# A change to a kernel

A Trainium2 kernel in raw Bass for eight cores. Each change is traced through the code before it is run; then its result is given, and at the end why.

## The inputs

From the reference program:

~~~python
D_MODEL = 1024
BATCH = 8
SEQ = 2048
DEPTH = 1
DEC_BATCH = 128
DEC_SEQ = 8
PAST_LEN = 16384
MIX_WIDTH = D_MODEL
SGU_WIDTH = MIX_WIDTH // 2
SGU_GROUPS = 8
SGU_GROUP_DIM = SGU_WIDTH // SGU_GROUPS
SGU_CHUNK = 128
RET_WIDTH = MIX_WIDTH - SGU_WIDTH
RET_HEADS = 4
RET_DK = RET_WIDTH // RET_HEADS
RET_DV = RET_WIDTH // RET_HEADS
RET_CHUNK = 128
ROPE_THETA = 10000.0
PLE_DIM = 256
RMS_EPS = 1e-6
LN_EPS = 1e-5
IN_WIDTH = 3 * SGU_WIDTH + RET_HEADS * (2 * RET_DK + 2 * RET_DV)
def setup_inputs(seed: int = 0) -> dict:
    key = jax.random.key(seed)
    ks = jax.random.split(key, 16)
    f32 = jnp.float32
    nrm = lambda k, shape, s: jax.random.normal(k, shape, f32) * s
    return {
        "x_prompt": nrm(ks[0], (BATCH, SEQ, D_MODEL), 1.0),
        "x_sample": nrm(ks[1], (DEC_BATCH, DEC_SEQ, D_MODEL), 1.0),
        "state_ret": nrm(ks[2], (DEPTH, DEC_BATCH, RET_HEADS, RET_DK, RET_DV), 0.5),
        "p_prompt": nrm(ks[3], (DEPTH, BATCH, SEQ, PLE_DIM), 1.0),
        "p_sample": nrm(ks[4], (DEPTH, DEC_BATCH, DEC_SEQ, PLE_DIM), 1.0),
        "w_in": nrm(ks[5], (DEPTH, D_MODEL, IN_WIDTH), D_MODEL ** -0.5),
        "w_out": nrm(ks[6], (DEPTH, MIX_WIDTH, D_MODEL), MIX_WIDTH ** -0.5),
        "norm_pre": 1.0 + nrm(ks[7], (DEPTH, D_MODEL), 0.05),
        "norm_post": 1.0 + nrm(ks[8], (DEPTH, D_MODEL), 0.05),
        "sgu_w": nrm(ks[9], (DEPTH, SGU_GROUPS, SGU_CHUNK, SGU_CHUNK), SGU_CHUNK ** -0.5),
        "sgu_b": 1.0 + nrm(ks[10], (DEPTH, SGU_GROUPS, SGU_CHUNK), 0.1),
        "sgu_ln": 1.0 + nrm(ks[11], (DEPTH, SGU_WIDTH), 0.05),
        "ret_gn": 1.0 + nrm(ks[12], (DEPTH, RET_HEADS * RET_DV), 0.05),
        "w_ple_proj": nrm(ks[13], (DEPTH, PLE_DIM, D_MODEL), PLE_DIM ** -0.5),
        "w_ple_gate": nrm(ks[14], (DEPTH, D_MODEL, D_MODEL), D_MODEL ** -0.5),
    }
~~~

## The kernel

This version passes the check below. Parts that the changes do not touch are left out, as marked.

~~~python
import numpy as np
from contextlib import ExitStack
import concourse.bass as bass
import concourse.mybir as mybir
from concourse.bass_utils import run_bass_kernel_spmd
F32 = mybir.dt.float32
BF16 = mybir.dt.bfloat16
ALU = mybir.AluOpType
AF = mybir.ActivationFunctionType
NCORES = 8
D = 1024
SEQ = 2048
# ... lines 13 to 19 left out
NSLOT = 4
# ... lines 21 to 74 left out
PLAIN_NAMES = [("wout", k) for k in range(4, 8)] + [("wple", k) for k in range(2)] + ["wsTs", "x4"]
# ... lines 76 to 85 left out
def build_program():
# ... lines 87 to 103 left out
    wsT_d = din("wsT", [128, 8, 128])
    wsTs_d = din("wsTs", [128, 8, 128])
# ... lines 106 to 113 left out
    with st:
# ... lines 115 to 126 left out
        dd = sb("dd", [128, 4, 128])
# ... lines 128 to 132 left out
        identb = sb("identb", [128, 128], BF16)
        wsT = sb("wsTb", [128, 8, 128], BF16)
        wsTs = sb("wsTsb", [128, 8, 128], BF16)
        mhalf = sb("mhalf", [128, 4])
        X = [sb("x%d" % i, [128, D]) for i in range(NSLOT)]
        A = [sb("xt%d" % i, [128, 8, 128], BF16) for i in range(NSLOT)]
        QK = [sb("qk%d" % i, [128, 8, 128], BF16) for i in range(NSLOT)]
        VX = [sb("vx%d" % i, [128, 512], BF16) for i in range(NSLOT)]
        KRB = [sb("kr%d" % i, [128, 512], BF16) for i in range(NSLOT)]
        SUB = [sb("su%d" % i, [128, 512]) for i in range(NSLOT)]
        PT = [sb("pt%d" % i, [128, 2, 128], BF16) for i in range(NSLOT)]
        RP = [sb("rope%d" % i, [128, 256]) for i in range(NSLOT)]
        QR = [sb("qr%d" % i, [128, 512], BF16) for i in range(NSLOT)]
        VB = [sb("vb%d" % i, [128, 512], BF16) for i in range(2)]
        VH = [sb("vh%d" % i, [128, 512], BF16) for i in range(2)]
        SC = [sb("sc%d" % i, [128, 4, 128], BF16) for i in range(2)]
        TMP = [sb("tmp%d" % i, [128, 512]) for i in range(6)]
        BA = [sb("ba%d" % i, [128, 1024]) for i in range(2)]
        Sst = sb("Sst", [128, 4, 128])
        Sbf = [sb("Sbf%d" % i, [128, 4, 128], BF16) for i in range(2)]
        stat = [sb("stat%d" % i, [128, 64]) for i in range(NSLOT)]
        ZZ = psum("z", [128, 1024])
# ... lines 155 to 166 stand in the diff
        d_y = [st.enter_context(nc.semaphore("d_y%d" % i)) for i in range(NSLOT)]
        d_st = [st.enter_context(nc.semaphore("d_st%d" % i)) for i in range(5)]
        d_wo = [st.enter_context(nc.semaphore("d_wo%d" % i)) for i in range(2)]
        d_wg = [st.enter_context(nc.semaphore("d_wg%d" % i)) for i in range(4)]
        d_sb = [st.enter_context(nc.semaphore("d_sb%d" % i)) for i in range(4)]
        d_ss = [st.enter_context(nc.semaphore("d_ss%d" % i)) for i in range(5)]
        d_c = sems("dma", "ld_ident ld_cf ld_gT ld_gln ld_gn ld_bT ld_gpost ld_p st_v st_sp st_yt0 st_yt1")
        def cfs(name):
            o, w = CF[name]
            return cf[:, o:o + w]
        def h4(ap):
            return ap.rearrange("p (h n) -> p h n", h=4)
        def flat(ap):
            return ap.rearrange("p k n -> p (k n)")
        stg = [stage[:, i * 1024:(i + 1) * 1024] for i in range(4)] + [xst[:], BA[0][:], BA[1][:]]
        stb = stage[:].bitcast(BF16)
        S0f = [stage[:, i * 512:(i + 1) * 512] for i in range(3)] + [SUB[2][:], SUB[3][:]]
        S0B_AT = [11, 12, 13, 14, 15, 2, 3, 4, 5, None, 0, 1, 6, 7, 8, 9]
        S0b = [SUB[2][:].bitcast(BF16)[:, 0:512] if j is None else stb[:, j * 512:(j + 1) * 512] for j in S0B_AT]
# ... lines 186 to 189 left out
        def sl(pos):
            return pos % NSLOT
# ... lines 192 to 194 left out
        def gb(i):
            return GG[:, i * 512:(i + 1) * 512]
        def kr_of(pos):
            return KRS if pos == SPOS else KRB[sl(pos)][:]
        def su_of(pos):
            return SUB[pos if pos < 4 else pos % 2][:]
# ... lines 201 to 224 left out
        def ms(pos):
            return sc_(pos, 1, 2)
        def rstd(pos):
            return sc_(pos, 2, 3)
        def rms(pos):
            return sc_(pos, 3, 4)
        def e2(pos):
            return sc_(pos, 4, 8)
        def gve(pos):
            return sc_(pos, 8, 12)
        def grs(pos):
# ... lines 236 to 238 left out
        def ms2(pos):
            return sc_(pos, 17, 18)
        def rstd2(pos):
            return sc_(pos, 18, 19)
        def mv(pos):
            return sc_(pos, 25, 27)
        def ve(pos):
            return sc_(pos, 27, 28)
        def rs(pos):
            return sc_(pos, 28, 29)
        def x_count(pos):
            return 16 * (pos // NSLOT + 1)
# ... lines 251 to 259 left out
        def sp_program(e):
            wd, wa = dve_s["wd"], act_s["wa"]
            def free_slot(name):
# ... lines 263 to 266 left out
                if was == "wsT":
                    e.wait_ge(dve_s["wsT"], 1)
                elif was[0] == "w":
                    e.wait_ge(wd, W_AT[was[1:]])
                    e.wait_ge(wa, W_AT[was[1:]])
                else:
                    e.wait_ge(wd if was[1] % 2 == 0 else wa, PLAIN_AT[was])
# ... lines 274 to 282 left out
            def x_load(pos):
                if pos >= NSLOT:
                    e.wait_ge(d_y[sl(pos)], x_count(pos - NSLOT))
                e.dma_start(out=X[sl(pos)][:], in_=x_d[TILE[pos]]).then_inc(d_x[sl(pos)], 16)
            def rope_load(pos):
                if pos >= NSLOT:
                    e.wait_ge(dve_s["rotk"], pos - NSLOT + 1)
                e.dma_start(out=RP[sl(pos)][:], in_=rope_d[TILE[pos]]).then_inc(d_rp[sl(pos)], 16)
            def xT_load(pos):
                if pos == 4:
                    e.wait_ge(wd, W_AT[SLOT_LIST[4][-1][1:]])
                    e.wait_ge(wa, W_AT[SLOT_LIST[4][-1][1:]])
                else:
                    e.wait_ge(pool_s["xt"], pos - 4)
                e.dma_start(out=xst[:], in_=xT_d[TILE[pos]]).then_inc(d_stg[4], 16)
            def p_load(pos):
                if pos > 0:
                    e.wait_ge(pool_s["pt"], pos)
                e.dma_start(out=pst[:], in_=pT_d[TILE[pos]]).then_inc(d_c["ld_p"], 16)
            def y_store(pos):
                e.wait_ge(dve_s["y"], pos + 1)
                dst = ys if pos == SPOS else yp[TILE[pos] * 128:(TILE[pos] + 1) * 128, :]
                e.dma_start(out=dst, in_=X[sl(pos)][:]).then_inc(d_y[sl(pos)], 16)
            def state_load(f):
# ... lines 307 to 309 left out
                if f == 19:
                    e.wait_ge(dve_s["mixa"], 4)
# ... lines 312 to 316 left out
            def state_store(b):
                i = (16 + b) % 5
                e.wait_ge(dve_s["s1"], b + 1)
                gi, h = b // 4, b % 4
                e.dma_start(out=ss_out[4 * gi:4 * gi + 4, h].rearrange("b d e -> d b e"), in_=h4(S0f[i])).then_inc(d_ss[i], 16)
            e.dma_start(out=cf[:, 0:128], in_=cf_d[:, 0:128]).then_inc(d_c["ld_ident"], 16)
            x_load(0)
            e.dma_start(out=gT[:], in_=gT_d).then_inc(d_c["ld_gT"], 16)
# ... lines 325 to 333 left out
            e.dma_start(out=cf[:, 128:CF_W], in_=cf_d[:, 128:CF_W]).then_inc(d_c["ld_cf"], 16)
# ... lines 335 to 338 left out
            e.dma_start(out=gln[:], in_=gvec_d[:, 1024:1536]).then_inc(d_c["ld_gln"], 16)
# ... lines 340 to 344 left out
            plain("wsT", wsT_d.rearrange("p g n -> p (g n)"))
            e.dma_start(out=gn[:], in_=gn_d).then_inc(d_c["ld_gn"], 16)
            e.dma_start(out=bT[:], in_=bT_d).then_inc(d_c["ld_bT"], 16)
# ... lines 348 to 356 left out
            e.dma_start(out=gpost[:], in_=gvec_d[:, 0:1024]).then_inc(d_c["ld_gpost"], 16)
# ... lines 358 to 362 left out
            plain("wsTs", wsTs_d.rearrange("p g n -> p (g n)"))
# ... lines 364 to 374 left out
            for pos in range(5, NPOS):
# ... lines 376 to 378 left out
                if pos == SPOS + 1:
                    e.wait_ge(dve_s["svn"], SPOS + 2)
                    e.dma_start(out=v_out, in_=tsv(SPOS)[:]).then_inc(d_c["st_v"], 16)
# ... lines 382 to 401 left out
            e.wait_ge(dve_s["S"], prompt_tiles(NCH))
            e.dma_start(out=sp_out.rearrange("h d e -> d h e"), in_=Sst[:]).then_inc(d_c["st_sp"], 16)
            y_store(NCH - 1)
            dst = yp[TILE[NCH] * 128:(TILE[NCH] + 1) * 128, :]
            for m in range(2):
                e.wait_ge(dve_s["ty"], m + 1)
                e.dma_start(out=dst[:, m * 512:(m + 1) * 512], in_=X[sl(NCH)][:, m * 512:(m + 1) * 512]).then_inc(d_c["st_yt%d" % m], 16)
            for i in range(NSLOT):
                e.wait_ge(d_y[i], 16 * len([p for p in range(NCH) if sl(p) == i]))
            for i in range(5):
                e.wait_ge(d_ss[i], 16 * len([b for b in range(16) if (16 + b) % 5 == i]))
            e.wait_ge(d_c["st_v"], 16)
            e.wait_ge(d_c["st_sp"], 16)
            e.wait_ge(d_c["st_yt0"], 16)
            e.wait_ge(d_c["st_yt1"], 16)
        def pe_program(e):
            wd, wa = dve_s["wd"], act_s["wa"]
            z_done = {nb: pe_s[Z_DONE[nb]] for nb in Z_DONE}
            z_free = {SU: act_s["su"], SV: act_s["sv"], SG: act_s["sg"], ZQ: dve_s["rotq"], ZK: dve_s["rotk"],
# ... lines 421 to 435 stand in the diff
                    if pos < 4:
                        e.wait_ge(dve_s["xtd"], pos + 1)
                        e.wait_ge(act_s["xta"], pos + 1)
                    else:
                        e.wait_ge(pool_s["xt"], pos - 3)
                i = Z_AT[pos, nb]
                if i >= 2:
                    p2, n2 = Z_ORDER[i - 2]
                    e.wait_ge(z_free[n2], p2 + 1)
                for k in range(8):
                    if pos == 0 and k % 2 == 0:
                        e.wait_ge(wd, W_AT[nb, k // 2])
                        e.wait_ge(wa, W_AT[nb, k // 2])
                    m = e.matmul(out=zb(pos, nb), lhsT=A[sl(pos)][:, k, :], rhs=win[:, k, nb * 512:(nb + 1) * 512], start=(k == 0), stop=(k == 7))
                m.then_inc(z_done[nb], 1)
            def qktr(pos):
                if pos >= 1:
                    e.wait_ge(pool_s["qr"], pos + 1)
                else:
                    e.wait_ge(dve_s["ident"], 1)
                    e.wait_ge(pool_s["qr"], 1)
                e.wait_ge(pool_s["kr"], pos + 1)
                for h in range(4):
                    e.transpose(out=PTv[:, h, :], in_=qr_of(pos)[:, h * 128:(h + 1) * 128], identity=identb[:])
                for h in range(4):
                    m = e.transpose(out=PTv[:, 4 + h, :], in_=kr_of(pos)[:, h * 128:(h + 1) * 128], identity=identb[:])
                m.then_inc(pe_s["qkt"], 1)
            def scores(pos):
# ... lines 464 to 467 left out
                m.then_inc(pe_s["sc"], 1)
            def uu(pos):
                e.wait_ge(pool_s["vh"], pos + 1)
                g = h4(gb(3))
                kr = KRB[sl(pos)]
                for h in range(4):
                    m = e.matmul(out=g[:, h, :], lhsT=kr[:, h * 128:(h + 1) * 128], rhs=VH[pos % 2][:, h * 128:(h + 1) * 128], start=True, stop=True)
                m.then_inc(pe_s["u"], 1)
            def oo(pos):
                t = TILE[pos]
                e.wait_ge(dve_s["sc"], pos + 1)
# ... lines 479 to 486 left out
            def sgu(pos):
                e.wait_ge(pool_s["vx7"], 1) if pos == SPOS else e.wait_ge(dve_s["vx"], pos + 1 if pos < SPOS else pos)
                if pos == 0:
                    e.wait_ge(dve_s["wsT"], 1)
                if pos == SPOS:
                    e.wait_ge(dve_s["wsTs"], 1)
                ps = gb(2)
                ws = wsTs if pos == SPOS else wsT
# ... lines 495 to 497 left out
            def mixtr(pos):
                e.wait_ge(dve_s["mixa"], pos + 1)
                e.wait_ge(pool_s["mixb"], pos + 1)
                for h in range(4):
                    e.transpose(out=PTv[:, h, :], in_=VX[sl(pos)][:, h * 128:(h + 1) * 128], identity=identb[:])
                for h in range(4):
                    m = e.transpose(out=PTv[:, 4 + h, :], in_=KRB[sl(pos)][:, h * 128:(h + 1) * 128], identity=identb[:])
                m.then_inc(pe_s["mxt"], 1)
            def out_half(pos, n):
                if n == 0:
                    e.wait_ge(act_s["mx"], pos + 1)
                for k in range(8):
                    if pos == 0 and n == 0:
                        if k >= 4:
                            e.wait_ge(wd if k % 2 == 0 else wa, PLAIN_AT["wout", k])
                        elif k % 2 == 0:
                            e.wait_ge(d_wo[k // 2], 16)
                    m = e.matmul(out=gb(og(pos) + n), lhsT=A[sl(pos)][:, k, :], rhs=wout[:, k, n * 512:(n + 1) * 512], start=(k == 0), stop=(k == 7))
                m.then_inc(pe_s["out"], 1)
            def x1tr(pos):
                e.wait_ge(dve_s["x1b"], pos + 1)
# ... lines 519 to 521 left out
            def gate(pos):
                e.wait_ge(act_s["x1"], pos + 1)
# ... lines 524 to 530 left out
            def ple(pos):
                e.wait_ge(pool_s["pt"], pos + 1)
                for n in range(2):
                    for k in range(2):
                        if pos == 0 and n == 0:
                            e.wait_ge(wd if k == 0 else wa, 31)
                        m = e.matmul(out=gb(pg(pos) + n), lhsT=PT[sl(pos)][:, k, :], rhs=wple[:, k, n * 512:(n + 1) * 512], start=(k == 0), stop=(k == 1))
                m.then_inc(pe_s["ple"], 1)
            def s_inter(b):
                if b == 0:
                    e.wait_ge(dve_s["ot"], SPOS)
# ... lines 542 to 548 left out
            def s_out():
                e.wait_ge(dve_s["sc"], SPOS + 1)
# ... lines 551 to 560 left out
            def s_upd(b):
                gi, h = b // 4, b % 4
                if b == 0:
                    e.wait_ge(dve_s["vm"], 1)
# ... lines 565 to 697 left out
            for pos in range(5, NCH):
# ... lines 699 to 708 left out
                e.wait_ge(dve_s["S"], prompt_tiles(u))
                ple(u - 1)
                fill(pos, 0, 1)
                e.wait_ge(act_s["x1"], u)
# ... lines 713 to 717 left out
                e.wait_ge(act_s["th"], u)
# ... lines 719 to 724 left out
                e.wait_ge(dve_s["th"], u)
# ... lines 726 to 728 left out
                if pos != SPOS:
                    uu(pos)
                    e.wait_ge(dve_s["ot"], u + 1)
                    if pos > SPOS:
                        e.wait_ge(dve_s["s1"], 16 - len(upd))
# ... lines 734 to 751 left out
            e.wait_ge(dve_s["mixa"], last)
            e.wait_ge(dve_s["S"], prompt_tiles(last - 1))
            ple(last - 2)
            z(last, SV)
            e.wait_ge(act_s["x1"], last - 1)
            qktr(last)
            z(last, ZV)
            e.wait_ge(dve_s["th"], last - 1)
# ... lines 760 to 763 left out
            e.wait_ge(dve_s["ot"], last)
            oo(last)
            z(last, SG)
            e.wait_ge(dve_s["sc"], last + 1)
            sgu(last)
            z(last, RG)
            e.wait_ge(act_s["th"], last - 1)
# ... lines 771 to 777 left out
            for n in range(2):
                for k in range(8):
                    m = e.matmul(out=ZZ[:, n * 512:(n + 1) * 512], lhsT=A[s][:, k, :], rhs=wout[:, k, n * 512:(n + 1) * 512], start=(k == 0), stop=(k == 7))
# ... lines 781 to 783 left out
            e.wait_ge(act_s["x1"], last)
            for k in range(8):
                e.matmul(out=gb(og(last - 1)), lhsT=A[sl(last - 1)][:, k, :], rhs=wgate[:, k, 0:512], start=(k == 0), stop=(k == 7))
            e.wait_ge(dve_s["mixa"], last + 1)
            e.wait_ge(dve_s["S"], prompt_tiles(last))
            ple(last - 1)
            e.wait_ge(dve_s["tx1b"], 1)
            for k in range(4):
                m = e.transpose(out=PTv[:, k, :], in_=QK[s][:, k, :], identity=identb[:])
            m.then_inc(pe_s["tx1"], 1)
            for k in range(8):
                m = e.matmul(out=gb(og(last - 1) + 1), lhsT=A[sl(last - 1)][:, k, :], rhs=wgate[:, k, 512:1024], start=(k == 0), stop=(k == 7))
            m.then_inc(pe_s["gate"], 1)
            e.wait_ge(dve_s["td"], 2)
            e.wait_ge(act_s["tx1a"], 1)
            for mm in range(2):
                for k in range(4):
                    e.matmul(out=ZZ[:, mm * 512:(mm + 1) * 512], lhsT=A[s][:, k, :], rhs=wgate[:, k, mm * 512:(mm + 1) * 512], start=(k == 0), stop=False)
                if mm == 0:
                    e.wait_ge(dve_s["tx1b"], 2)
                    for k in range(4, 8):
                        m = e.transpose(out=PTv[:, k, :], in_=QK[s][:, k, :], identity=identb[:])
                    m.then_inc(pe_s["tx1"], 1)
            e.wait_ge(act_s["th"], last)
            e.wait_ge(pool_s["pt"], last + 1)
# ... lines 809 to 813 left out
            for mm in range(2):
                for k in range(4, 8):
                    m = e.matmul(out=ZZ[:, mm * 512:(mm + 1) * 512], lhsT=A[s][:, k, :], rhs=wgate[:, k, mm * 512:(mm + 1) * 512], start=False, stop=(k == 7))
                m.then_inc(pe_s["tgate"], 1)
        def act_program(e):
            wa = act_s["wa"]
            def w_cast(nb, c):
                i, k = SLOT_OF["w", nb, c], 2 * c + 1
                if nb == ZQ and c == 0:
                    e.wait_ge(d_c["ld_gT"], 16)
                e.wait_ge(d_stg[i], 16 * SLOT_USE["w", nb, c])
                e.activation(out=win[:, k, nb * 512:(nb + 1) * 512], in_=stg[i][:, 512:1024], func=AF.Identity, scale=gT[:, k:k + 1]).then_inc(wa, 1)
            def plain(name, dst, scale):
                i = SLOT_OF[name]
                e.wait_ge(d_stg[i], 16 * SLOT_USE[name])
                if name[0] == "wout" and name[1] >= 4:
                    if name[1] == 5:
                        e.wait_ge(d_c["ld_gn"], 16)
                    e.activation(out=dst, in_=stg[i], func=AF.Identity, scale=gn[:, name[1] - 4:name[1] - 3]).then_inc(wa, 1)
                else:
                    e.activation(out=dst, in_=stg[i], func=AF.Copy, scale=scale).then_inc(wa, 1)
            def sq(pos):
                if pos == 4:
                    e.wait_ge(d_stg[SLOT_OF["x4"]], 16 * SLOT_USE["x4"])
                else:
                    e.wait_ge(d_x[sl(pos)], x_count(pos))
                xin = stg[SLOT_OF["x4"]] if pos == 4 else X[sl(pos)][:]
# ... lines 841 to 849 stand in the diff
                e.activation(out=VB[pos % 2][:], in_=zb(pos, ZV), func=AF.Identity, scale=rms(pos)).then_inc(act_s["vb"], 1)
            def sv(pos):
                if pos == 0:
                    e.wait_ge(pool_s["rstd"], 4)
                if pos < 4:
                    e.wait_ge(pool_s["kr"], 2 if pos < 2 else 3)
                else:
                    e.wait_ge(pool_s["kr"] if pos == SPOS else pool_s["qr"], pos + 1)
                e.wait_ge(pe_s["z_sv"], pos + 1)
                e.activation(out=tsv(pos)[:], in_=zb(pos, SV), func=AF.Gelu_apprx_tanh, scale=rstd(pos)).then_inc(act_s["sv"], 1)
            def su(pos):
                e.wait_ge(pe_s["z_su"], pos + 1)
                e.activation(out=su_of(pos), in_=zb(pos, SU), func=AF.Gelu_apprx_tanh, scale=rstd(pos)).then_inc(act_s["su"], 1)
            def sg(pos):
                if pos < 4:
                    e.wait_ge(pool_s["mixb"], (2, 2, 3, 3)[pos])
                else:
                    e.wait_ge(pool_s["kr"], pos + 1)
                e.wait_ge(pe_s["z_sg"], pos + 1)
                e.activation(out=tsg(pos)[:], in_=zb(pos, SG), func=AF.Silu, scale=rstd(pos)).then_inc(act_s["sg"], 1)
            def g2(pos):
                if pos == 3:
                    e.wait_ge(pool_s["mixb"], 1)
                if pos == 4:
                    e.wait_ge(pool_s["sgm"], 4)
                if pos > 4:
                    e.wait_ge(pool_s["mixb"], pos)
                e.wait_ge(pe_s["z_rg"], pos + 1)
                e.activation(out=tg2(pos)[:], in_=zb(pos, RG), func=AF.Silu, scale=rstd(pos)).then_inc(act_s["g2"], 1)
            def qk(pos):
                e.wait_ge(pe_s["qkt"], pos + 1)
                e.activation(out=QK[sl(pos)][:], in_=PTv, func=AF.Copy).then_inc(act_s["qk"], 1)
            def sbf(pos):
                t = TILE[pos]
                e.wait_ge(dve_s["S"], prompt_tiles(pos))
                e.activation(out=Sbf[(t + 1) % 2][:], in_=Sst[:], func=AF.Copy).then_inc(act_s["sbf"], 1)
            def mx(pos):
                e.wait_ge(pe_s["mxt"], pos + 1)
                e.activation(out=A[sl(pos)][:], in_=PTv, func=AF.Copy).then_inc(act_s["mx"], 1)
            def dump(pos):
                e.wait_ge(pe_s["out"], 2 * pos + 2)
                e.activation(out=flat(A[sl(pos)][:]), in_=GG[:, og(pos) * 512:(og(pos) + 2) * 512], func=AF.Square, accum_out=ssq2(pos)).then_inc(act_s["dump"], 1)
            def x1(pos):
                e.wait_ge(pe_s["x1t"], pos + 1)
                e.activation(out=A[sl(pos)][:], in_=PTv, func=AF.Copy).then_inc(act_s["x1"], 1)
            def th(pos):
                if pos < 4:
                    e.wait_ge(dve_s["x1"], pos + 3) if pos < 2 else e.wait_ge(dve_s["y"], pos - 1)
# ... lines 898 to 900 left out
                e.activation(out=bth(pos)[:], in_=GG[:, gg(pos) * 512:(gg(pos) + 2) * 512], func=AF.Tanh, scale=0.5).then_inc(act_s["th"], 1)
            def so():
                e.wait_ge(pe_s["so"], 1)
                e.wait_ge(pool_s["mixb"], SPOS)
                e.activation(out=tot(SPOS)[:], in_=gb(4), func=AF.Copy).then_inc(act_s["so"], 1)
            sq(0)
            xta(0)
            for c in range(4):
                w_cast(ZQ, c)
            for p in range(1, 4):
                sq(p)
                xta(p)
# ... lines 913 to 973 left out
            x1(2)
            plain(("wple", 1), wple[:, 1, :], 0.5)
            th(1)
            sq(4)
            x1(3)
            th(2)
# ... lines 980 to 987 left out
            for pos in range(5, NCH):
                u = pos - 1
                th(u - 1)
# ... lines 991 to 1000 left out
                x1(u)
# ... lines 1002 to 1007 left out
            th(last - 2)
# ... lines 1009 to 1025 left out
            x1(last - 1)
            for n in range(2):
                e.wait_ge(pe_s["tx1"], n + 1)
                e.activation(out=A[s][:, 4 * n:4 * n + 4, :], in_=PTv[:, 4 * n:4 * n + 4, :], func=AF.Copy).then_inc(act_s["tx1a"], 1)
                if n == 0:
                    th(last - 1)
# ... lines 1032 to 1034 left out
        def dve_program(e):
            wd = dve_s["wd"]
            def w_cast(nb, c):
                i, k = SLOT_OF["w", nb, c], 2 * c
                if nb == ZQ and c == 0:
                    e.wait_ge(d_c["ld_gT"], 16)
                e.wait_ge(d_stg[i], 16 * SLOT_USE["w", nb, c])
                e.tensor_scalar(out=win[:, k, nb * 512:(nb + 1) * 512], in0=stg[i][:, 0:512], scalar1=gT[:, k:k + 1], scalar2=None, op0=ALU.mult).then_inc(wd, 1)
            def plain(name, dst, half=False):
                i = SLOT_OF[name]
                e.wait_ge(d_stg[i], 16 * SLOT_USE[name])
                if name[0] == "wout" and name[1] >= 4:
                    if name[1] == 4:
                        e.wait_ge(d_c["ld_gn"], 16)
                    e.tensor_scalar(out=dst, in0=stg[i], scalar1=gn[:, name[1] - 4:name[1] - 3], scalar2=None, op0=ALU.mult).then_inc(wd, 1)
                elif half:
                    e.tensor_scalar(out=dst, in0=stg[i], scalar1=0.5, scalar2=None, op0=ALU.mult).then_inc(wd, 1)
                else:
# ... lines 1053 to 1061 stand in the diff
                cos2 = RP[sl(pos)][:, 0:128].unsqueeze(1).to_broadcast([128, 4, 128])
                sin2 = RP[sl(pos)][:, 128:256].rearrange("p (a n) -> p a n", a=2).unsqueeze(1).to_broadcast([128, 4, 2, 64])
                if nb == ZQ:
                    e.wait_ge(d_rp[sl(pos)], x_count(pos))
                    if pos == 3:
                        e.wait_ge(pool_s["qr"], 1)
                    if pos == 4:
                        e.wait_ge(pool_s["sgm"], 4)
                    if pos > 4 and pos - 1 != SPOS:
                        e.wait_ge(dve_s["vx"], pos if pos <= SPOS else pos - 1)
                else:
                    if pos < 3:
                        e.wait_ge(pool_s["qr"], pos + 2)
                    elif pos == 3:
                        e.wait_ge(pool_s["kr"], 1)
                    elif pos == 4:
                        e.wait_ge(pool_s["mixb"], 4)
                    else:
                        e.wait_ge(pool_s["sgm"], pos)
                    if pos == SPOS + 1:
                        e.wait_ge(d_c["st_v"], 16)
                e.wait_ge(pe_s[Z_DONE[nb]], pos + 1)
                e.tensor_tensor(out=h4(ra[:]), in0=h4(z), in1=cos2, op=ALU.mult)
                e.tensor_tensor(out=rb[:].rearrange("p (h a n) -> p h a n", h=4, a=2),
                                in0=z.rearrange("p (h a n) -> p h a n", h=4, a=2)[:, :, ::-1, :], in1=sin2,
                                op=ALU.mult).then_inc(dve_s["rotq" if nb == ZQ else "rotk"], 1)
            def st6(pos):
                e.wait_ge(act_s["sv"], pos + 1)
                e.bn_stats(out=sc_(pos, 19, 25), in_=tsv(pos)[:]).then_inc(dve_s["st6"], 1)
            def mv_(pos):
                e.wait_ge(dve_s["st6"], pos + 1)
                e.bn_aggr(out=mv(pos), in_=sc_(pos, 19, 25)).then_inc(dve_s["mv"], 1)
            def svn(pos):
                t = tsv(pos)[:]
                e.wait_ge(pool_s["rs"], pos + 1)
                e.tensor_scalar(out=t, in0=t, scalar1=mv(pos)[:, 0:1], scalar2=rs(pos), op0=ALU.subtract, op1=ALU.mult).then_inc(dve_s["svn"], 1)
            def vx(pos):
                t = tsv(pos)[:]
                if pos == 0:
                    e.wait_ge(d_c["ld_gln"], 16)
                if pos == SPOS:
                    e.wait_ge(dve_s["svn"], pos + 1)
                    e.tensor_tensor(out=t, in0=t, in1=gln[:], op=ALU.mult).then_inc(dve_s["svn"], 1)
                else:
                    e.wait_ge(dve_s["svn"], pos + 1 if pos < SPOS else pos + 2)
                    e.tensor_tensor(out=VX[sl(pos)][:], in0=t, in1=gln[:], op=ALU.mult).then_inc(dve_s["vx"], 1)
            def scm(pos):
                g = h4(gb(2))
                if pos == 0:
                    e.wait_ge(pool_s["dd"], 1)
                e.wait_ge(pe_s["sc"], pos + 1)
                if pos == SPOS:
                    for h in range(4):
                        m = e.scalar_tensor_tensor(out=SC[pos % 2][:, h, :], in0=g[:, h, :], scalar=cfs("dcols")[:, h:h + 1], in1=cfs("tms"),
                                                   op0=ALU.mult, op1=ALU.mult)
                    m.then_inc(dve_s["sc"], 1)
                else:
                    e.tensor_tensor(out=SC[pos % 2][:], in0=g, in1=dd[:], op=ALU.mult).then_inc(dve_s["sc"], 1)
            def sup(pos):
# ... lines 1121 to 1123 left out
                if t > 0:
                    e.wait_ge(act_s["sbf"], t)
                    e.wait_ge(dve_s["S"], t)
                if t == 0:
                    e.tensor_copy(out=Sst[:], in_=u).then_inc(dve_s["S"], 1)
                else:
# ... lines 1130 to 1132 left out
                    m.then_inc(dve_s["S"], 1)
            def gst(pos, h):
# ... lines 1135 to 1137 left out
                if h == 3:
                    m.then_inc(dve_s["gst"], 1)
            def gmv(pos):
                e.wait_ge(dve_s["gst"], pos + 1)
                for h in range(4):
                    m = e.bn_aggr(out=sc_(pos, 53 + 2 * h, 55 + 2 * h), in_=sc_(pos, 29 + 6 * h, 35 + 6 * h))
                m.then_inc(dve_s["gmv"], 1)
            def ot(pos):
                t = tot(pos)
                if pos == 3:
                    e.wait_ge(pool_s["mixb"], 1)
                if pos == 4:
                    e.wait_ge(pool_s["sgm"], 2)
                if pos > 4:
                    e.wait_ge(pool_s["mixb"], pos)
                e.wait_ge(pool_s["grs"], pos + 1)
                for h in range(4):
                    m = e.tensor_scalar(out=t[:, h * 128:(h + 1) * 128], in0=h4(gb(ob(pos)))[:, h, :], scalar1=sc_(pos, 53 + 2 * h, 54 + 2 * h),
                                        scalar2=grs(pos)[:, h:h + 1], op0=ALU.subtract, op1=ALU.mult)
                m.then_inc(dve_s["ot"], 1)
            def sgb(pos):
                if pos == 0:
                    e.wait_ge(d_c["ld_bT"], 16)
# ... lines 1161 to 1163 left out
                e.tensor_tensor(out=g8, in0=g8, in1=bT[:, c:c + 8].unsqueeze(2).to_broadcast([128, 8, 64]), op=ALU.add).then_inc(dve_s["sgb"], 1)
            def mixa(pos):
                e.wait_ge(pool_s["sgm"], pos + 1)
                e.wait_ge(dve_s["sgb"], pos + 1)
                e.tensor_tensor(out=VX[sl(pos)][:], in0=su_of(pos), in1=gb(2), op=ALU.mult).then_inc(dve_s["mixa"], 1)
            def dmul(pos):
                g = GG[:, og(pos) * 512:(og(pos) + 2) * 512]
                if pos == 0:
                    e.wait_ge(d_c["ld_gpost"], 16)
                    e.wait_ge(act_s["wa"], 28)
                if 2 <= pos < 4:
                    e.wait_ge(dve_s["x1"], pos - 1)
                if pos >= 4:
                    e.wait_ge(dve_s["y"], 3) if pos == 4 else e.wait_ge(dve_s["x1"], pos)
                e.wait_ge(pool_s["rstd2"], pos + 1)
                e.scalar_tensor_tensor(out=bd(pos)[:], in0=g, scalar=rstd2(pos), in1=gpost[:], op0=ALU.mult, op1=ALU.mult).then_inc(dve_s["d"], 1)
            def x1(pos):
                e.wait_ge(dve_s["d"], pos + 1)
                e.tensor_tensor(out=X[sl(pos)][:], in0=X[sl(pos)][:], in1=bd(pos)[:], op=ALU.add).then_inc(dve_s["x1"], 1)
            def x1b(pos):
                e.wait_ge(dve_s["x1"], pos + 1)
                e.tensor_copy(out=flat(QK[sl(pos)][:]), in_=X[sl(pos)][:]).then_inc(dve_s["x1b"], 1)
            def thm(pos):
                e.wait_ge(act_s["th"], pos + 1)
                e.wait_ge(pe_s["ple"], pos + 1)
                e.scalar_tensor_tensor(out=bth(pos)[:], in0=bth(pos)[:], scalar=1.0, in1=GG[:, pg(pos) * 512:(pg(pos) + 2) * 512], op0=ALU.add, op1=ALU.mult).then_inc(dve_s["th"], 1)
            def yadd(pos):
                e.wait_ge(dve_s["th"], pos + 1)
                e.tensor_tensor(out=X[sl(pos)][:], in0=X[sl(pos)][:], in1=bth(pos)[:], op=ALU.add).then_inc(dve_s["y"], 1)
            def s1(b):
                i = (16 + b) % 5
                e.wait_ge(d_st[i], 16 * ((16 + b) // 5 - (2 if i else 3)))
                e.wait_ge(pe_s["su7"], b + 1)
                e.scalar_tensor_tensor(out=S0f[i], in0=S0f[i], scalar=float(GAM[b % 4] ** 8), in1=gb(4), op0=ALU.mult, op1=ALU.add).then_inc(dve_s["s1"], 1)
            def km(gi):
# ... lines 1199 to 1204 stand in the diff
            xtd(1)
            rot(0, ZQ)
            xtd(2)
            rot(1, ZQ)
            xtd(3)
            w_cast(ZK, 0)
            rot(2, ZQ)
            w_cast(ZK, 1)
            rot(3, ZQ)
            w_cast(ZK, 2)
            w_cast(ZK, 3)
            for p in range(4):
                w_cast(SV, p)
                rot(p, ZK)
            w_cast(SU, 0)
            w_cast(SU, 1)
            st6(0)
            w_cast(SU, 2)
            mv_(0)
            st6(1)
            w_cast(SU, 3)
            mv_(1)
            svn(0)
            w_cast(ZV, 0)
            vx(0)
            svn(1)
            w_cast(ZV, 1)
            vx(1)
            st6(2)
            st6(3)
# ... lines 1235 to 1237 left out
            svn(2)
            svn(3)
            scm(0)
            w_cast(ZV, 3)
            vx(2)
            vx(3)
            i1 = SLOT_OF["wsT"]
            e.wait_ge(d_stg[i1], 16 * SLOT_USE["wsT"])
            e.tensor_tensor(out=wsT[:], in0=stg[i1].rearrange("p (g n) -> p g n", g=8),
                            in1=cfs("tm").unsqueeze(1).to_broadcast([128, 8, 128]), op=ALU.mult).then_inc(dve_s["wsT"], 1)
# ... lines 1248 to 1252 left out
            for h in range(4):
                gst(0, h)
            gmv(0)
# ... lines 1256 to 1259 left out
            for h in range(4):
                gst(1, h)
            gmv(1)
            sup(2)
            ot(0)
            for c in range(2):
                w_cast(SG, c)
            for h in range(4):
                gst(2, h)
            gmv(2)
            ot(1)
            for c in range(2, 4):
                w_cast(SG, c)
            for h in range(4):
                gst(3, h)
            gmv(3)
            sup(3)
            ot(2)
            sgb(0)
            mixa(0)
            plain(("wout", 4), wout[:, 4, :])
            sgb(1)
            mixa(1)
            ot(3)
# ... lines 1284 to 1301 left out
            e.wait_ge(d_stg[i3], 16 * SLOT_USE["wsTs"])
            e.tensor_tensor(out=wsTs[:], in0=stg[i3].rearrange("p (g n) -> p g n", g=8),
                            in1=cfs("tms").unsqueeze(1).to_broadcast([128, 8, 128]), op=ALU.mult).then_inc(dve_s["wsTs"], 1)
# ... lines 1305 to 1323 left out
            for pos in range(5, NCH):
# ... lines 1325 to 1343 left out
                if pos == SPOS:
# ... lines 1345 to 1351 left out
                    e.wait_ge(pool_s["kr"], SPOS + 1)
                    for gi in range(3):
                        km(gi)
                    e.wait_ge(dve_s["km"], 3)
# ... lines 1356 to 1389 left out
            e.wait_ge(pool_s["rstd2"], last + 1)
            for n in range(2):
                c0, c1 = n * 512, (n + 1) * 512
                e.scalar_tensor_tensor(out=BA[0][:, c0:c1], in0=ZZ[:, c0:c1], scalar=rstd2(last), in1=gpost[:, c0:c1], op0=ALU.mult, op1=ALU.mult).then_inc(dve_s["td"], 1)
                e.wait_ge(dve_s["td"], n + 1)
                e.tensor_tensor(out=X[s][:, c0:c1], in0=X[s][:, c0:c1], in1=BA[0][:, c0:c1], op=ALU.add).then_inc(dve_s["tx1"], 1)
                e.wait_ge(dve_s["tx1"], n + 1)
                e.tensor_copy(out=flat(QK[s][:, 4 * n:4 * n + 4, :]), in_=X[s][:, c0:c1]).then_inc(dve_s["tx1b"], 1)
            thm(last - 1)
            yadd(last - 1)
            for m in range(2):
# ... lines 1401 to 1403 left out
                e.scalar_tensor_tensor(out=BA[0][:, c0:c1], in0=BA[0][:, c0:c1], scalar=1.0, in1=gb(m), op0=ALU.add, op1=ALU.mult).then_inc(dve_s["tg"], 1)
                e.wait_ge(dve_s["tg"], m + 1)
                e.tensor_tensor(out=X[s][:, c0:c1], in0=X[s][:, c0:c1], in1=BA[0][:, c0:c1], op=ALU.add).then_inc(dve_s["ty"], 1)
        def pool_program(e):
# ... lines 1408 to 1411 left out
            def chain(pos):
                e.wait_ge(act_s["sq"], pos + 1)
                e.tensor_scalar(out=ms(pos), in0=ssq(pos), scalar1=1.0 / D, scalar2=RMS_EPS, op0=ALU.mult, op1=ALU.add).then_inc(pool_s["ms"], 1)
                e.wait_ge(pool_s["ms"], pos + 1)
                e.tensor_tensor(out=rstd(pos), in0=ms(pos), in1=mhalf[:, 0:1], op=ALU.pow).then_inc(pool_s["rstd"], 1)
                if pos >= 4:
                    gn_eps(pos)
                e.wait_ge(pool_s["rstd"], pos + 1)
                e.tensor_tensor(out=rms(pos), in0=rstd(pos), in1=rstd(pos), op=ALU.mult).then_inc(pool_s["rms"], 1)
            def gn_eps(pos):
                if pos == 0:
                    e.wait_ge(d_c["ld_cf"], 16)
                e.tensor_scalar(out=e2(pos), in0=cfs("gepss" if pos == SPOS else "geps"), scalar1=ms(pos), scalar2=None, op0=ALU.mult).then_inc(pool_s["e2"], 1)
            def xt(pos):
                e.wait_ge(d_stg[4], 16 * (XT_USE0 + pos))
                e.wait_ge(pe_s["gate"], pos - 3)
                e.tensor_copy(out=flat(A[sl(pos)][:]), in_=xst[:]).then_inc(pool_s["xt"], 1)
            def pt(pos):
                e.wait_ge(d_c["ld_p"], 16 * (pos + 1))
                if pos >= 4:
                    e.wait_ge(pe_s["ple"], pos - 3)
                e.tensor_copy(out=flat(PT[sl(pos)][:]), in_=pst[:]).then_inc(pool_s["pt"], 1)
            def qr(pos):
                ra, rb = tq(pos)
                e.wait_ge(dve_s["rotq"], pos + 1)
                e.tensor_tensor(out=qr_of(pos), in0=ra[:], in1=rb[:], op=ALU.add).then_inc(pool_s["qr"], 1)
            def kr(pos):
                ra, rb = tk(pos)
                if pos == SPOS:
                    e.wait_ge(dve_s["wd"], 31)
                    e.wait_ge(act_s["wa"], 31)
                e.wait_ge(dve_s["rotk"], pos + 1)
                e.tensor_tensor(out=kr_of(pos), in0=ra[:], in1=rb[:], op=ALU.add).then_inc(pool_s["kr"], 1)
            def vh(pos):
                wk = cfs("wkvs" if pos == SPOS else "wkv")
                e.wait_ge(act_s["vb"], pos + 1)
                e.tensor_tensor(out=h4(VH[pos % 2][:]), in0=h4(VB[pos % 2][:]), in1=wk.unsqueeze(2).to_broadcast([128, 4, 128]), op=ALU.mult).then_inc(pool_s["vh"], 1)
            def lnr(pos):
                e.wait_ge(dve_s["mv"], pos + 1)
                e.tensor_scalar(out=ve(pos), in0=mv(pos)[:, 1:2], scalar1=LN_EPS, scalar2=None, op0=ALU.add).then_inc(pool_s["ve"], 1)
                e.wait_ge(pool_s["ve"], pos + 1)
                e.tensor_tensor(out=rs(pos), in0=ve(pos), in1=mhalf[:, 0:1], op=ALU.pow).then_inc(pool_s["rs"], 1)
            def sgm(pos):
                e.wait_ge(act_s["sg"], pos + 1)
                e.tensor_tensor(out=su_of(pos), in0=su_of(pos), in1=tsg(pos)[:], op=ALU.mult).then_inc(pool_s["sgm"], 1)
            def mixb(pos):
                e.wait_ge(act_s["g2"], pos + 1)
                e.wait_ge(dve_s["ot"], pos + 1)
                e.tensor_tensor(out=KRB[sl(pos)][:], in0=tot(pos)[:], in1=tg2(pos)[:], op=ALU.mult).then_inc(pool_s["mixb"], 1)
            def gnr(pos):
                gm = sc_(pos, 53, 61).rearrange("p (h a) -> p h a", h=4)
                e.wait_ge(pool_s["e2"], pos + 1)
                e.wait_ge(dve_s["gmv"], pos + 1)
                e.tensor_tensor(out=gve(pos), in0=gm[:, :, 1], in1=e2(pos), op=ALU.add).then_inc(pool_s["gve"], 1)
                e.wait_ge(pool_s["gve"], pos + 1)
                e.tensor_tensor(out=grs(pos), in0=gve(pos), in1=mhalf[:], op=ALU.pow).then_inc(pool_s["grs"], 1)
            def r2(pos):
                e.wait_ge(act_s["dump"], pos + 1)
                e.tensor_scalar(out=ms2(pos), in0=ssq2(pos), scalar1=1.0 / D, scalar2=RMS_EPS, op0=ALU.mult, op1=ALU.add).then_inc(pool_s["ms2"], 1)
                e.wait_ge(pool_s["ms2"], pos + 1)
                e.tensor_tensor(out=rstd2(pos), in0=ms2(pos), in1=mhalf[:, 0:1], op=ALU.pow).then_inc(pool_s["rstd2"], 1)
            def s0(b):
                if b == 0:
                    e.wait_ge(dve_s["wd"], 31)
                    e.wait_ge(act_s["wa"], 31)
                if b == 9:
                    e.wait_ge(dve_s["mixa"], 3)
                e.dma_start(out=h4(S0b[b]), in_=st_in[b].rearrange("h d e -> d h e")).then_inc(d_sb[b // 4], 16)
# ... lines 1480 to 1485 stand in the diff
            chain(3)
            e.wait_ge(d_c["ld_cf"], 16)
            for h in range(4):
                m = e.tensor_scalar(out=dd[:, h, :], in0=cfs("tm"), scalar1=cfs("dcol")[:, h:h + 1], scalar2=None, op0=ALU.mult)
            m.then_inc(pool_s["dd"], 1)
            qr(1)
            qr(2)
            gn_eps(0)
            qr(3)
            for p in range(1, 4):
                gn_eps(p)
            for p in range(4):
                kr(p)
            lnr(0)
            lnr(1)
            lnr(2)
            lnr(3)
            vh(0)
            vh(1)
            wout_load(0)
            vh(2)
            gnr(0)
            wout_load(1)
            vh(3)
            gnr(1)
            mixb(0)
            gnr(2)
            wgate_load(0)
            mixb(1)
            gnr(3)
            wgate_load(1)
            sgm(0)
            mixb(2)
            sgm(1)
            wgate_load(2)
            mixb(3)
            sgm(2)
            wgate_load(3)
            sgm(3)
            r2(0)
            r2(1)
            pt(0)
            r2(2)
            pt(1)
            r2(3)
            pt(2)
            xt(4)
            pt(3)
            qr(4)
            chain(4)
            xt(5)
            kr(4)
            vh(4)
            pt(4)
            lnr(4)
            xt(6)
            sgm(4)
            chain(5)
            gnr(4)
            pt(5)
# ... lines 1546 to 1550 left out
            for pos in range(5, NCH):
                u = pos - 1
                mixb(u)
                qr(pos)
                kr(pos)
                s0s(pos, 1)
                vh(pos)
                s0s(pos, 2)
                if pos + 2 < NPOS:
                    xt(pos + 2)
                if pos + 1 < NPOS:
                    pt(pos + 1)
# ... lines 1563 to 1567 left out
                if pos == SPOS:
                    e.wait_ge(dve_s["svn"], SPOS + 2)
                    e.tensor_copy(out=VX[sl(SPOS)][:], in_=tsv(SPOS)[:]).then_inc(pool_s["vx7"], 1)
# ... lines 1571 to 1588 left out
            e.tensor_scalar(out=sc_(q, 61, 62), in0=ssq2(q), scalar1=1.0 / D, scalar2=RMS_EPS, op0=ALU.mult, op1=ALU.add).then_inc(pool_s["tms"], 1)
            e.wait_ge(act_s["lsq"], 2)
            e.wait_ge(pool_s["tms"], 1)
            e.tensor_scalar(out=ms2(q), in0=sc_(q, 62, 63), scalar1=1.0 / D, scalar2=sc_(q, 61, 62), op0=ALU.mult, op1=ALU.add).then_inc(pool_s["ms2"], 1)
            e.wait_ge(pool_s["ms2"], q + 1)
            e.tensor_tensor(out=rstd2(q), in0=ms2(q), in1=mhalf[:, 0:1], op=ALU.pow).then_inc(pool_s["rstd2"], 1)
            e.wait_ge(act_s["tsq"], 1)
            e.tensor_scalar(out=sc_(last, 61, 62), in0=ssq2(last), scalar1=1.0 / D, scalar2=RMS_EPS, op0=ALU.mult, op1=ALU.add).then_inc(pool_s["tms"], 1)
            e.wait_ge(act_s["tsq"], 2)
            e.wait_ge(pool_s["tms"], 2)
            e.tensor_scalar(out=ms2(last), in0=sc_(last, 62, 63), scalar1=1.0 / D, scalar2=sc_(last, 61, 62), op0=ALU.mult, op1=ALU.add).then_inc(pool_s["ms2"], 1)
            e.wait_ge(pool_s["ms2"], last + 1)
            e.tensor_tensor(out=rstd2(last), in0=ms2(last), in1=mhalf[:, 0:1], op=ALU.pow).then_inc(pool_s["rstd2"], 1)
# ... lines 1602 to 1613 left out
def _prep(x_prompt, x_sample, state_ret, p_prompt, p_sample, w_in, w_out, norm_pre, norm_post,
# ... lines 1615 to 1624 left out
    wsT = np.ascontiguousarray(sgu_w.transpose(2, 0, 1))
    wsTs = np.zeros((128, 8, 128), np.float32)
# ... lines 1627 to 1656 left out
~~~

## The check

Each version is built for the chip and then run in the instruction-level simulator with its race detector on. The run must end, and the outputs must be finite and agree with the reference within bounds. A version can fail by a data race, a semaphore race, a deadlock, NaN or inf, wrong values, a read of memory that it has not written, or a refusal by the build. The simulator fills memory that was never written with NaN and refuses most reads of bytes that still belong to an earlier tile.

## Change 1, to the kernel above

~~~diff
--- before.py
+++ after.py
@@ -155,12 +155,14 @@
         TT = psum("t", [128, 512])
         GG = psum("g", [128, 2560])
         PTv = TT[:].bitcast(BF16).rearrange("p (k n) -> p k n", k=8)
+        GGb = GG[:].bitcast(BF16)
+        XB = [SUB[i][:].bitcast(BF16) for i in range(4)]
         def sems(eng, names):
             return {n: st.enter_context(nc.semaphore(eng + "_" + n)) for n in names.split()}
         pe_s = sems("pe", "xt z_su z_sv z_sg z_q z_k z_v z_rg qkt sc u o sgu mxt out x1t gate ple si so su7 tout tple tx1 tgate")
         act_s = sems("act", "sq xta wa vb sv su sg g2 qk sbf mx dump x1 th so lsq tsq tx1a tth")
-        dve_s = sems("dve", "ident xtd wd rotq rotk st6 mv svn vx sc S gst gmv ot mixa d x1 x1b th y vm km s1 sgb wsT wsTs td tx1 tx1b tg ty")
-        pool_s = sems("pool", "mhalf ms rstd rms e2 dd qr kr vh ve rs sgm mixb gve grs ms2 rstd2 pt xt vx7 tms")
+        dve_s = sems("dve", "ident xb xtd wd rotq rotk st6 mv svn vx sc S gst gmv ot mixa d x1 x1b th y vm km s1 sgb wsT wsTs td tx1 tx1b tg ty")
+        pool_s = sems("pool", "mhalf ms rstd rms e2 dd qr kr vh ve rs sgm mixb gve grs ms2 rstd2 pt xt vx7 tms xb")
         d_stg = [st.enter_context(nc.semaphore("d_stg%d" % i)) for i in range(NSTG)]
         d_x = [st.enter_context(nc.semaphore("d_x%d" % i)) for i in range(NSLOT)]
         d_rp = [st.enter_context(nc.semaphore("d_rp%d" % i)) for i in range(NSLOT)]
@@ -421,15 +423,17 @@
                       ZV: act_s["vb"], RG: act_s["g2"]}
             def xtr(pos):
                 g0 = 2 * (pos % 2)
-                gx = GG[:, g0 * 512:(g0 + 2) * 512].rearrange("p (k n) -> p k n", k=8)
-                e.wait_ge(d_x[sl(pos)], x_count(pos))
+                gx = GGb[:, g0 * 1024:(g0 + 2) * 1024].rearrange("p (a k n) -> p a k n", a=2, k=8)
                 if pos == 0:
-                    e.wait_ge(d_c["ld_ident"], 16)
+                    e.wait_ge(dve_s["ident"], 1)
+                    e.wait_ge(dve_s["xb"], 1)
+                else:
+                    e.wait_ge(pool_s["xb"], pos)
                 for n in range(2):
                     if pos >= 2:
                         e.wait_ge(dve_s["xtd"] if n == 0 else act_s["xta"], pos - 1)
                     for k in range(4 * n, 4 * n + 4):
-                        m = e.transpose(out=gx[:, k, :], in_=X[sl(pos)][:, k * 128:(k + 1) * 128], identity=cfs("ident"))
+                        m = e.transpose(out=gx[:, n, k % 4, :], in_=XB[pos][:, k * 128:(k + 1) * 128], identity=identb[:])
                     m.then_inc(pe_s["xt"], 1)
             def z(pos, nb):
                 if nb == ZQ:
@@ -841,9 +845,9 @@
                 e.activation(out=flat(QK[sl(pos)][:]), in_=xin, func=AF.Square, accum_out=ssq(pos)).then_inc(act_s["sq"], 1)
             def xta(pos):
                 g0 = 2 * (pos % 2)
-                gx = GG[:, g0 * 512:(g0 + 2) * 512].rearrange("p (k n) -> p k n", k=8)
+                gx = GGb[:, g0 * 1024:(g0 + 2) * 1024].rearrange("p (a k n) -> p a k n", a=2, k=8)
                 e.wait_ge(pe_s["xt"], 2 * pos + 2)
-                e.activation(out=A[sl(pos)][:, 4:8, :], in_=gx[:, 4:8, :], func=AF.Copy).then_inc(act_s["xta"], 1)
+                e.activation(out=A[sl(pos)][:, 4:8, :], in_=gx[:, 1, 0:4, :], func=AF.Copy).then_inc(act_s["xta"], 1)
             def vb(pos):
                 e.wait_ge(pool_s["rms"], pos + 1)
                 e.wait_ge(pe_s["z_v"], pos + 1)
@@ -1053,9 +1057,9 @@
                     e.tensor_copy(out=dst, in_=stg[i]).then_inc(wd, 1)
             def xtd(pos):
                 g0 = 2 * (pos % 2)
-                gx = GG[:, g0 * 512:(g0 + 2) * 512].rearrange("p (k n) -> p k n", k=8)
+                gx = GGb[:, g0 * 1024:(g0 + 2) * 1024].rearrange("p (a k n) -> p a k n", a=2, k=8)
                 e.wait_ge(pe_s["xt"], 2 * pos + 1)
-                e.tensor_copy(out=A[sl(pos)][:, 0:4, :], in_=gx[:, 0:4, :]).then_inc(dve_s["xtd"], 1)
+                e.tensor_copy(out=A[sl(pos)][:, 0:4, :], in_=gx[:, 0, 0:4, :]).then_inc(dve_s["xtd"], 1)
             def rot(pos, nb):
                 ra, rb = tq(pos) if nb == ZQ else tk(pos)
                 z = zb(pos, nb)
@@ -1199,6 +1203,8 @@
                 e.tensor_scalar(out=KM[gi], in0=KRS, scalar1=cfs("gm4")[:, gi:gi + 1], scalar2=None, op0=ALU.mult).then_inc(dve_s["km"], 1)
             e.wait_ge(d_c["ld_ident"], 16)
             e.tensor_copy(out=identb[:], in_=cfs("ident")).then_inc(dve_s["ident"], 1)
+            e.wait_ge(d_x[0], 16)
+            e.tensor_copy(out=XB[0], in_=X[0][:]).then_inc(dve_s["xb"], 1)
             xtd(0)
             for c in range(4):
                 w_cast(ZQ, c)
@@ -1480,6 +1486,9 @@
             e.memset(mhalf[:], -0.5).then_inc(pool_s["mhalf"], 1)
             e.wait_ge(pool_s["mhalf"], 1)
             chain(0)
+            for p in range(1, 4):
+                e.wait_ge(d_x[p], 16)
+                e.tensor_copy(out=XB[p], in_=X[p][:]).then_inc(pool_s["xb"], 1)
             chain(1)
             qr(0)
             chain(2)
~~~

### Trace

1. Hunks in order.
 - Names: `GGb`, a bf16 view of `GG`; `XB`, bf16 views of `SUB[0..3]`; semaphores `dve xb` and `pool xb`.
 - PE `xtr`: output goes to `GGb`, input comes from `XB[pos]`, identity is `identb`; the `d_x` and `ld_ident` waits give way to `ident`/`xb`.
 - ACT `xta` and DVE `xtd`: read the new bf16 layout.
 - DVE start: copies `X[0]` to `XB[0]`.
 - Pool start: three copies `X[1..3]` to `XB[1..3]`, between `chain(0)` and `chain(1)`.

2. Shapes. `SUB[i]` is [128, 512] fp32, 2048 bytes per partition, so `XB[i]` is [128, 1024] bf16, matching `X[i]` with D = 1024. `GG` is 2560 fp32, or five 2 KiB banks; `GGb` has 5120 columns, 1024 per bank. For pos 0, g0 = 0 and the slice 0:2048 splits as a=2, k=8, n=128. For pos 1 and 3, g0 = 2 and the slice is 2048:4096. Everything is in bounds.

3. Do writer and reader agree on indices? `xtr` writes `gx[:, n, k % 4, :]`: k = 0..3 go to bank g0, slots 0..3; k = 4..7 go to bank g0+1, slots 0..3. `xtd` reads `gx[:, 0, 0:4, :]` into `A[..., 0:4]`, and `xta` reads `gx[:, 1, 0:4, :]` into `A[..., 4:8]`. They agree, and slots 4..7 of each bank are never read by these copies.

4. Bank sharing: can DVE read bank g0 while PE writes it? The half increment is `m.then_inc(pe_s["xt"], 1)` after n = 0; `xtd` waits 2*pos+1, and from then on PE is in bank g0+1. For pos 2 the code waits `xtd` >= 1 before rewriting bank 0 and `xta` >= 1 before bank 1; pos 3 waits for 2 on banks 2 and 3. The old fp32 layout filled the same bank per half, so the waits still pair with the right readers.

5. Is the transpose legal? Input, identity and output are all bf16. The Trainium skill's PSUM page says a transpose writes the input dtype uncast, and that 2-byte elements go out as 4-byte pairs, each landing correctly where runs are even and start on a 4-byte boundary. Here the runs are 128 elements and the starts are multiples of 256 bytes. The same page says such a transpose clears the bank's bits but keeps its data. So four per bank coexist, nothing accumulating in between inside `xtr`; `gb` matmuls shown later, such as `uu`, begin with `start=True`.

6. Who writes `identb` and `XB` before the first read? `identb` comes from the DVE copy with `dve_s["ident"]`, and `xtr(0)` waits for it. `XB[0]` comes from DVE with `dve xb`, waited at 1. `XB[1]`, `[2]`, `[3]` come from Pool, and `xtr(pos)` waits `pool xb` >= pos: 1, 2, 3. The Pool increments follow p = 1, 2, 3, and completion of each requires all eight cores. GpSimd is strict FIFO per core, so the count cannot reach 2 with copy 2 unfinished. Later positions need no second `ident` wait, since PE already passed it.

7. Removed waits: does dropping `d_x` in `xtr` lose an order? PE no longer reads `X`; the copies wait `d_x[p]` >= 16 themselves. `x_count` for positions 0..3 is 16. A second load into a slot goes through `x_load` with pos >= 4, gated on `d_y`, so no other DMA can supply that 16. `ld_ident` is waited by DVE ahead of the `identb` copy.

8. Is `SUB` live with something else this early? Printed users are `su_of`, `S0f[3..4]`, `S0b` at b = 9 (waiting `mixa` 3), and the f == 19 load (waiting `mixa` 4). `su(pos)` writes `SUB[pos]` after `z_su` >= pos+1. `z` of pos < 4 waits `xtd` and `xta` pos+1 when it starts `A`, and `xta` follows `xtr(pos)`'s last transpose. Hence the read of `XB[pos]` is finished before ACT overwrites it, and its write precedes the read. The helper bodies at 201 to 224 are partly left out. The slot waits shown (`rot` on `qr`/`kr`, `sv` on `kr`) suit rotation through the six `TMP` buffers; that is an inference, not a printed fact.

9. Is `X[p]` modified while Pool still reads it? DVE `x1(pos)` comes after `rstd2`, far past PE's use of `XB[pos]`, which itself waited for the copy. ACT `sq` only reads `X`. No conflict.

10. Deadlock on Pool: the three copies stand before `chain(1)` and `qr(0)`, so `qr(0)` now needs all x loads. Does the load of `X[3]` depend on `qr(0)`? The SP lines 325 to 333 are left out, but the old DVE order bounds them: `xtd(3)` precedes `w_cast(ZK, 0)` and needed `X[3]` through `xtr(3)`, so the load could not wait for more than `wd` = 4. ACT likewise had `sq`/`xta` 1 to 3 directly after four `ZQ` casts, so `wa` is at most 4. Those four casts on each engine wait on `d_stg` and `ld_gT`, with `xtd(0)` and `xta(0)` ahead of them, which need only `xtr(0)`.

11. Does `xtr(0)` depend on Pool? No: its waits are DVE `ident` and `xb`, which need SP's first loads only. `chain(0)` needs `sq(0)`, first on ACT. Then copies 1..3 need DMAs only, so `xtr(1..3)` proceed. `rot(3, ZQ)` waits `qr` 1, which needs `rotq` 1 and the copies; `rot(0, ZQ)` needs `z(0, ZQ)` and no Pool result. `chain(1)` needs `sq` 2; on ACT that follows `xta(0)` and the casts. No cycle appears.

12. Values: before, fp32 transposes were rounded to bf16 on the copy into `A`; now rounding precedes the transpose. Each element is rounded once either way, and the bf16 transpose passes it on. `sq` still reads fp32 `X`, so the RMS is unaffected.

13. Operands and space: Pool touches only SBUF, as required; DVE and ACT read bf16 PSUM, which is allowed at element alignment. No new buffers arise. Two semaphores more leave the visible lists below the 256 on the core, of which some are reserved.

14. Weighing: no fault was followed to a failure. The riskiest new access is `XB` sharing `SUB`; the wait `e.wait_ge(pe_s["z_su"], pos + 1)` closes it, behind `z`'s `xtd`/`xta` waits. The remaining doubt is in unprinted PE, SP and helper lines. A pass is expected.

Verdict before the run: it passes the check (chance of passing: 88 in 100).

### Result

The version passed the check. It also gave the right result on a Trainium2 chip.

## Why change 1 passed

A near version failed with a data race:

~~~text
PsumBankConflict: PSUM bank conflict (core 0): DVE READ(ps_g) and the earlier PE WRITE(ps_g) both use PSUM bank 3, partitions 0-31, and nothing orders them: the earlier instruction is PE instruction #8 and engine DVE is only synchronized with PE instructions through #4.
Prior Instruction I-393 :  PE Matmult out=[dt.bfloat16@ps_g_set+896:[[5120, 128], [1, 128]]] in=[dt.bfloat16@s_identb_set:[[128, 128], [1, 128]], dt.bfloat16@s_su0_set+896:[[1024, 128], [1, 128]]] start_tensor_calc=True stop_tensor_calc=True is_transpose=True tile_size=(128, 128) tile_position=(0, 0)  update:S[pe_xt]++1
[cut]
~~~

From that version to this one:

~~~diff
--- before.py
+++ after.py
@@ -424,5 +424,5 @@
             def xtr(pos):
                 g0 = 2 * (pos % 2)
-                gx = GGb[:, g0 * 1024:(g0 + 1) * 1024].rearrange("p (k n) -> p k n", k=8)
+                gx = GGb[:, g0 * 1024:(g0 + 2) * 1024].rearrange("p (a k n) -> p a k n", a=2, k=8)
                 if pos == 0:
                     e.wait_ge(dve_s["ident"], 1)
@@ -434,5 +434,5 @@
                         e.wait_ge(dve_s["xtd"] if n == 0 else act_s["xta"], pos - 1)
                     for k in range(4 * n, 4 * n + 4):
-                        m = e.transpose(out=gx[:, k, :], in_=XB[pos][:, k * 128:(k + 1) * 128], identity=identb[:])
+                        m = e.transpose(out=gx[:, n, k % 4, :], in_=XB[pos][:, k * 128:(k + 1) * 128], identity=identb[:])
                     m.then_inc(pe_s["xt"], 1)
             def z(pos, nb):
@@ -846,7 +846,7 @@
             def xta(pos):
                 g0 = 2 * (pos % 2)
-                gx = GGb[:, g0 * 1024:(g0 + 1) * 1024].rearrange("p (k n) -> p k n", k=8)
+                gx = GGb[:, g0 * 1024:(g0 + 2) * 1024].rearrange("p (a k n) -> p a k n", a=2, k=8)
                 e.wait_ge(pe_s["xt"], 2 * pos + 2)
-                e.activation(out=A[sl(pos)][:, 4:8, :], in_=gx[:, 4:8, :], func=AF.Copy).then_inc(act_s["xta"], 1)
+                e.activation(out=A[sl(pos)][:, 4:8, :], in_=gx[:, 1, 0:4, :], func=AF.Copy).then_inc(act_s["xta"], 1)
             def vb(pos):
                 e.wait_ge(pool_s["rms"], pos + 1)
@@ -1058,7 +1058,7 @@
             def xtd(pos):
                 g0 = 2 * (pos % 2)
-                gx = GGb[:, g0 * 1024:(g0 + 1) * 1024].rearrange("p (k n) -> p k n", k=8)
+                gx = GGb[:, g0 * 1024:(g0 + 2) * 1024].rearrange("p (a k n) -> p a k n", a=2, k=8)
                 e.wait_ge(pe_s["xt"], 2 * pos + 1)
-                e.tensor_copy(out=A[sl(pos)][:, 0:4, :], in_=gx[:, 0:4, :]).then_inc(dve_s["xtd"], 1)
+                e.tensor_copy(out=A[sl(pos)][:, 0:4, :], in_=gx[:, 0, 0:4, :]).then_inc(dve_s["xtd"], 1)
             def rot(pos, nb):
                 ra, rb = tq(pos) if nb == ZQ else tk(pos)
~~~

The easiest break is PSUM bank sharing inside one position. `m.then_inc(pe_s["xt"], 1)` fires after k = 0..3, and `xtd` starts at `2 * pos + 1` while PE still writes k = 4..7. The line that keeps this right is `out=gx[:, n, k % 4, :]` with `a=2`: the second half goes to the next bank.

The near version took `GGb[:, g0 * 1024:(g0 + 1) * 1024]` and `out=gx[:, k, :]`. Eight bf16 blocks of 256 bytes fill exactly one 2 KiB bank. The message shows it: the write at `ps_g_set+896` from `s_su0_set+896` is k = 7 of position 0, PE instruction #8, and DVE was synchronized only through #4, which is k = 3. The DVE read is likely `xtd(0)`, which is not named. The columns were disjoint; the bank was not.

The PSUM skill page gives the rule: two engines on one bank and quadrant collide whichever columns they touch, reads against reads included. So the near `xta` and `xtd` also read one bank with no wait between them (the message shown does not report that pair). The kernel before the change was protected by width: four fp32 blocks of 512 bytes fill a bank, so each half had its own. The near version on a chip: not run.

The trace in hindsight. Step 4 decided it: it asked whether DVE can read a bank that PE is writing and closed it on the second half being in g0+1, the point where the near version failed.

Step 11 is false in "`rot(0, ZQ)` needs `z(0, ZQ)` and no Pool result": on the DVE queue `xtd(1)` stands before it, waits `pe_s["xt"]` at 3, and `xtr(1)` waits `pool_s["xb"]` at 1. Pool's copies precede `qr(0)`, so no cycle follows.

Step 8 rested partly on left-out slot helpers and step 10 on left-out SP lines; the pass settles both for these inputs in the simulator, and the correct chip result agrees.

To carry over. When PSUM blocks shrink from fp32 to bf16 and one engine reads the first half while PE writes the second, recount the bytes per half and check that each half still has its own 2 KiB bank, since disjoint columns do not separate two engines.
